# A change to a kernel

A Trainium2 kernel in Tile for eight cores. Each change is traced through the code before it is run; then its result is given, and at the end why.

## The inputs

From the reference program:

~~~python
D_MODEL = 1024
BATCH = 1
SEQ = 2048
DEPTH = 1
MIX_WIDTH = D_MODEL
FOURIER_WIDTH = MIX_WIDTH // 2
FOURIER_GROUPS = 8
FOURIER_GROUP_DIM = FOURIER_WIDTH // FOURIER_GROUPS
HYENA_WIDTH = MIX_WIDTH - FOURIER_WIDTH
HYENA_ORDER = 2
SHORT_CONV = 3
POS_BANDS = 16
POS_EMB_DIM = 1 + 2 * POS_BANDS
FILTER_HIDDEN = 64
FILTER_INNER_LAYERS = 2
N_DIRECTIONS = 2
IN_WIDTH = FOURIER_WIDTH + (HYENA_ORDER + 1) * HYENA_WIDTH
D_FF = 4 * D_MODEL
DECAY_TARGET = 1e-2
FAST_DECAY_PCT = 0.3
SLOW_DECAY_PCT = 1.5
MAX_DECAY = math.log(DECAY_TARGET) / FAST_DECAY_PCT
MIN_DECAY = math.log(DECAY_TARGET) / SLOW_DECAY_PCT
EPS = 1e-5
kernel_name = 'hybrid_fnet_hyena_parallel_block'
_drawn_inputs = setup_float32
def setup_float32(seed: int = 0) -> dict:
    key = jax.random.key(0)
    ks = jax.random.split(key, 20)
    f32 = jnp.float32
    def nrm(k, shape, scale):
        return jax.random.normal(k, shape, f32) * scale
    def gain(k, shape):
        return 1.0 + 0.02 * jax.random.normal(k, shape, f32)
    return {
        'x': jax.random.normal(ks[0], (BATCH, SEQ, D_MODEL), f32),
        'g_mix': gain(ks[1], (DEPTH, D_MODEL)),
        'w_in': nrm(ks[2], (DEPTH, D_MODEL, IN_WIDTH), D_MODEL ** -0.5),
        'conv_w': nrm(ks[3], (DEPTH, SHORT_CONV, (HYENA_ORDER + 1) * HYENA_WIDTH), SHORT_CONV ** -0.5),
        'conv_b': nrm(ks[4], (DEPTH, (HYENA_ORDER + 1) * HYENA_WIDTH), 0.01),
        'filt_w0': nrm(ks[5], (DEPTH, POS_EMB_DIM, FILTER_HIDDEN), POS_EMB_DIM ** -0.5),
        'filt_b0': nrm(ks[6], (DEPTH, FILTER_HIDDEN), 0.1),
        'filt_w_inner': nrm(ks[7], (DEPTH, FILTER_INNER_LAYERS, FILTER_HIDDEN, FILTER_HIDDEN), FILTER_HIDDEN ** -0.5),
        'filt_b_inner': nrm(ks[8], (DEPTH, FILTER_INNER_LAYERS, FILTER_HIDDEN), 0.1),
        'filt_freq': gain(ks[9], (DEPTH, FILTER_HIDDEN)),
        'filt_w_out': nrm(ks[10], (DEPTH, FILTER_HIDDEN, HYENA_ORDER * N_DIRECTIONS * HYENA_WIDTH), FILTER_HIDDEN ** -0.5),
        'long_d': nrm(ks[11], (DEPTH, HYENA_ORDER, HYENA_WIDTH), 0.1),
        'g_fourier': gain(ks[12], (DEPTH, FOURIER_WIDTH)),
        'g_hyena': gain(ks[13], (DEPTH, HYENA_WIDTH)),
        'w_out': nrm(ks[14], (DEPTH, MIX_WIDTH, D_MODEL), MIX_WIDTH ** -0.5),
        'g_mlp': gain(ks[15], (DEPTH, D_MODEL)),
        'w_fc1': nrm(ks[16], (DEPTH, D_MODEL, D_FF), D_MODEL ** -0.5),
        'w_fc2': nrm(ks[17], (DEPTH, D_FF, D_MODEL), D_FF ** -0.5),
        'g_final': gain(ks[18], (D_MODEL,)),
    }
def setup_float32(seed=0):
    import zlib
    import numpy as np
    out = dict(_drawn_inputs(seed))
    spreads = {}
    factors = {'g_fourier': 5.386, 'g_hyena': 5.459, 'g_mlp': 3.789, 'g_final': 2.909}
    for name, (base, spread) in spreads.items():
        noise = np.random.default_rng([zlib.crc32(name.encode()), seed]).standard_normal(out[name].shape)
        drawn = base * np.exp(spread * noise) if base else spread * noise
        out[name] = __import__('jax').numpy.asarray(drawn.astype(out[name].dtype))
    for name, factor in factors.items():
        out[name] = (out[name] * factor).astype(out[name].dtype)
    return out
def setup_inputs():
    return {k: jnp.asarray(v).astype(jnp.bfloat16) for k, v in setup_float32(0).items()}
~~~

## The kernel

This version passes the check below. Parts that the changes do not touch are left out, as marked.

~~~python
import math
import numpy as np
import concourse.bass as bass
from concourse import mybir
from concourse.libnrt import PhysicalAddress
from concourse.replica_groups import get_dma_mask_from_physical, logical_to_physical_core_id
BF = mybir.dt.bfloat16
F16 = mybir.dt.float16
F32 = mybir.dt.float32
ACTF = mybir.ActivationFunctionType
ALU = mybir.AluOpType
GROUPS = [list(range(8))]
CORES = ("core_a", "core_b", "hbm")
MAGIC = 12582912.0
EPS = 1e-5
ARRIVALS = 3 * 16 + 4 * 8
WARM = 9
GENOME = ([
    430, 430, 20730, 7530, 2330, 630, -12170, 4030, 12730, 630, -10170, -1870, 1430, 430, -27070, -13170, 430, 430, -24170,
    -18270, -6370, 12630, 430, -3070, -3970, -970, 2130, 19830, -3670, 2930, 430, 9030, 430, -16870, -6370, 430, 430, 17730,
    16530, -1770, -370, 2130, 11430, 3830, -3670, 1130, 430, 9030, 4730, 12530, 10330, 8930, -3670, -470, 6230, 12130,
    11530, 20030, 9930, -4670, -370, 4430, 430, -26470, -37070, 15830, 4530, -1070, 4930, 37030, -2570, -270, 10830, 3530,
# ... lines 23 to 61 left out
FOLD = {(0, 1, 3), (1, 1, 2), (1, 1, 3)}
NSCR = 20
KEEP = 3
KEEPS = 9
SEND = 2.1
VIA = {(1, 0), (1, 2)}
def input_shard_spec():
    return {
        "x": (None, CORES, None),
        "long_d": (None, None, CORES),
    }
def _block8(m):
    out = np.zeros((16, 8, 16, 8), np.float64)
    for c in range(8):
        out[:, c, :, c] = m
    return out.reshape(128, 128)
def _tables():
# ... lines 79 to 83 left out
    E = np.exp(-2j * np.pi * np.outer(n1, kk) / 256)
# ... lines 85 to 88 left out
    C, S = _block8(f16.real), _block8(-f16.imag)
    G = 2.0**-5
    E2 = np.exp(-2j * np.pi * np.outer(n1, k1) / 128)
    tw2 = np.repeat(np.exp(-2j * np.pi * np.outer(n2, k1) / 2048), 8, axis=0)
    def two(a, b, za=None, zb=None):
        a, b = a.copy(), b.copy().reshape(128, 16, 8)[:, :, ::-1].reshape(128, 128)
        rows = np.arange(128) % 8 == 0
        if za:
            a[rows] = 0
        if zb:
            b[rows] = 0
        return np.concatenate([a, b], axis=1)
# ... lines 101 to 125 left out
    D = np.zeros((64, 64))
# ... lines 127 to 150 left out
def _ap(base, off, dims):
    return bass.AP(base.tensor, base.offset + off, [list(base.ap[0])] + [list(d) for d in dims])
class _Hold:
    def __init__(self, tag):
        self.tag, self.t, self.slot, self.maker, self.users = tag, None, None, None, []
class _Op:
    def __init__(self, n, alts, fn, at):
        self.n, self.alts, self.fn, self.at = n, alts, fn, at
        self.deps, self.succ, self.new, self.use = [], [], [], []
        self.keep, self.tail = 1, 0.0
        self.start = self.end = self.eng = None
class Plan:
    SAME, CROSS, WINDOW = .13, .2, .12
    def __init__(self, slots, clock):
        self.slots, self.clock, self.ops = slots, dict(clock), []
        self.free = {t: [0.0] * len(v) for t, v in slots.items()}
        self.clock["X"] = 0.0
        self.holds, self.goal, self.clock0 = [], [], clock["T"]
    def hold(self, tag, slot=None, tile=None, at=0.0):
        h = _Hold(tag)
        self.holds.append(h)
        if tile is not None:
            h.slot, h.t = slot, tile
            self.free[tag][slot] = None
            h.at = at
        return h
# ... lines 177 to 194 left out
    def plan(self, genome):
# ... lines 196 to 207 left out
        SAME, CROSS = self.SAME, self.CROSS
# ... lines 209 to 287 left out
def kernel(tc, ins, outs):
    import ml_dtypes
    nc = tc.nc
    V, A, G, T, SY = nc.vector, nc.scalar, nc.gpsimd, nc.tensor, nc.sync
# ... lines 292 to 298 left out
    NA = cA_np.shape[1]
# ... lines 300 to 305 left out
    with tc.sbuf_pool(name="pers", bufs=1) as PP, tc.psum_pool(name="ps", bufs=4) as PS:
        BK = [PS.tile([128, 512], F32, name=f"bank{i}", tag=f"bank{i}", bufs=1) for i in range(8)]
        turn = {"a": 0, "b": 0}
        def bank(name, tag, dt=F32, n=512):
            tag = {"c": "a"}.get(tag, tag)
            i = turn[tag]
            turn[tag] = i + 1
            t = BK[5 + i % 3] if tag == "a" else BK[(i + 4) % 5]
            return t if dt == F32 else t[:].bitcast(dt)
        x = PP.tile([128, 2, 1024], BF, name="x")
        yT = PP.tile([128, 8, 2, 128], BF, name="yT")
        xT = PP.tile([128, 8, 2, 128], BF, name="xT", tag="hT")
        ident = PP.tile([128, 320], BF, name="ident")
        gv = PP.tile([128, 3, 8], BF, name="gv")
        gvf = PP.tile([128, 3, 8], F32, name="gvf")
        st = PP.tile([128, 40], F32, name="st")
        wout = PP.tile([128, 8, 1024], BF, name="wout", tag="w16")
        x1 = PP.tile([128, 2, 1024], F32, name="x1")
        big = lambda n: PP.tile([128, 8192], BF, name=n, tag="w1", bufs=4)
        mhalf = PP.tile([128, 16], F32, name="mhalf")
        gate = PP.tile([1, 64], BF, name="gate")
        G.memset(mhalf[:], -0.5)
        epst = PP.tile([128, 1], F32, name="epst")
        G.memset(epst[:], EPS)
        A.activation(st[:, 39:40], mhalf[:, 0:1], ACTF.Sin)
        def rstd(dst, src, n):
            G.tensor_scalar(out=dst, in0=src, scalar1=1.0 / n, scalar2=EPS, op0=ALU.mult, op1=ALU.add)
            G.tensor_tensor(out=dst, in0=dst, in1=mhalf[:, 0:dst.shape[-1]], op=ALU.pow)
        def rstd_act(dst, src, n):
            A.activation(dst, src, ACTF.Sqrt, scale=1.0 / n, bias=epst[:, 0:1])
            V.reciprocal(out=dst, in_=dst)
        FPC = tc.sbuf_pool(name="front", bufs=1)
        FP = FPC.__enter__()
        cA = FP.tile([128, NA], F16, name="cA")
        eN = FP.tile([128, 32, 128], F16, name="eN")
# ... lines 341 to 350 left out
        W0 = FP.tile([128, 3, 128], BF, name="W0")
        fb = FP.tile([128, 4], BF, name="fb")
        fbf = FP.tile([128, 8], F32, name="fbf")
        wos = FP.tile([64, 4, 64], BF, name="wos")
        wo = FP.tile([128, 2, 2, 2, 64], BF, name="wo")
        ldv = FP.tile([8, 16], BF, name="ldv")
        ldf = FP.tile([128, 16], F32, name="ldf")
        cwr = FP.tile([128, 256], BF, name="cwr")
        cwf = FP.tile([128, 8], F32, name="cwf")
        brow = FP.tile([128, 256], BF, name="brow")
        ones = FP.tile([128, 128], BF, name="ones")
        f32s = FP.tile([128, 128], F32, name="f32s")
        RT = FP.tile([128, 2, 3, 128], BF, name="RT")
        H = FP.tile([128, 8, 130], F16, name="H")
        H0 = FP.tile([128, 128], F16, name="H0")
        Pt = [FP.tile([128, 2052], BF, name=f"Pt{i}") for i in range(2)]
        wi = ins["w_in"][0]
        xs = FP.tile([128, 2, 1024], BF, name="xs", tag="sq", bufs=2)
        dg = FP.tile([128, 2, 128], F16, name="dg")
# ... lines 370 to 379 left out
        def load_win(win, col):
            for t, c in col:
                for q in range(4):
                    SY.dma_start(out=win[:].rearrange("p (k t c) -> p k t c", k=8, t=2)[:, 2 * q:2 * q + 2, t],
                                 in_=wi[q * 256:(q + 1) * 256, c:c + 512].rearrange("(k p) c -> p k c", p=128))
# ... lines 385 to 392 left out
        G.dma_start(out=wos[:], in_=ins["filt_w_out"][0].rearrange("a (e c) -> a e c", c=512)[:, :, own])
# ... lines 394 to 411 left out
        def open_exchange(dst):
            cm = tc.collective(replica_groups=GROUPS, shared_outs=[dst], sems=1)
            opened[:] = [cm, cm.__enter__(), dst]
        def exchange(src, pat):
            cm, cc, dst = opened
            (recv,) = cc.sems
            inc = cc.remote_dma_broadcast_einops(dst, src, remote_sem=recv, rearrange=pat)
            cc.wait_inc(recv, inc, acquire=[dst])
            cm.__exit__(None, None, None)
        landing = lambda i: Pt[i][:, 2:2050].rearrange("p (r f) -> p r f", r=8)
        def send(i):
            exchange(srcs[i].rearrange("p (s f) -> p s f", s=8), "R p S f -> S p R f")
        def mm_in(i, t, j, k, out_):
            c0 = k * 1024 + t * 512 + j * 128
            T.matmul(out_, lhsT=(winA, winB)[i][:, c0:c0 + 128], rhs=xT[:, k].rearrange("p b q -> p (b q)"), start=(k == 0), stop=(k == 7))
        def load_after(src, loads):
            first = SY.dma_start(out=gate[0:1, 0:src.shape[-1]], in_=src)
            with tc.issue_after(first.ins):
                loads()
        w1 = []
        def load_w1(q, h):
            if h == 0:
                w1.append(big(f"w1_{q}"))
            SY.dma_start(out=w1[q][:, h * 4096:(h + 1) * 4096].rearrange("p (k f) -> p k f", k=4),
                         in_=ins["w_fc1"][0, h * 512:(h + 1) * 512, q * 1024:(q + 1) * 1024].rearrange("(k p) f -> p k f", p=128))
        H2 = [FP.tile([128, 1024], F16, name=f"H2{j}", tag="h2", bufs=2) for j in range(2)]
# ... lines 438 to 451 left out
        E_ = mybir.EngineType
        order = tc.manual_schedule(engines={E_.PE, E_.DVE, E_.Activation, E_.Pool})
        order.__enter__()
        wz = FP.tile([128, 448], BF, name="wz")
# ... lines 456 to 459 left out
        A.activation(xs[:, 0], x[:, 0], ACTF.Square, accum_out=st[:, 0:1])
        V.scalar_tensor_tensor(out=xs[:, 1], in0=x[:, 1], scalar=1.0, in1=x[:, 1], op0=ALU.mult, op1=ALU.mult, accum_out=st[:, 1:2])
        rstd(st[:, 2:4], st[:, 0:2], 1024)
        rest_pool()
# ... lines 464 to 467 left out
        V.tensor_copy(fbf[64:128, 0:4], fb[0:64])
        V.tensor_scalar(out=fbf[:, 4:5], in0=fbf[:, 3:4], scalar1=1.0 / (2 * math.pi), scalar2=None, op0=ALU.mult)
        for j in range(3):
            V.tensor_mul(fbf[:, 5 + j:6 + j], fbf[:, j:j + 1], fbf[:, 4:5])
        def load_mid():
            SY.dma_start(out=cA[:, NA1:NA], in_=d_cA[:, NA1:NA])
            SY.dma_start(out=eN[:].rearrange("p a b -> p (a b)"), in_=d_eN[:, :])
            SY.dma_start(out=gv[:, 1], in_=ins["g_mlp"][0].rearrange("(k p) -> p k", p=128))
            SY.dma_start(out=gv[:, 2, 0:4], in_=ins["g_fourier"][0].rearrange("(k p) -> p k", p=128))
            SY.dma_start(out=gv[:, 2, 4:8], in_=ins["g_hyena"][0].rearrange("(k p) -> p k", p=128))
        def load_mid2():
            for k in range(2):
                SY.dma_start(out=wout[:, k * 4:k * 4 + 4], in_=ins["w_out"][0, k * 512:(k + 1) * 512].rearrange("(k p) d -> p k d", p=128))
            load_w1(0, 0)
            load_w1(0, 1)
        ENG = {"T": T, "V": V, "A": A, "G": G}
        flat = lambda t: t[:].rearrange("p a b c -> p (a b c)")
        pair = lambda t: t[:].rearrange("p (a b c) -> p a b c", a=2, b=2)
        s16 = FP.tile([128, 2, 16], F32, name="s16")
        ssb = FP.tile([128, 16], F32, name="ssb")
        Kr = FP.tile([128, 2, 8, 128], BF, name="Kr")
        Ki = FP.tile([128, 2, 8, 128], BF, name="Ki")
        Z = [FP.tile([128, 2, 8, 16, 8], BF, name=f"Z{i}") for i in range(2)]
        Yf = FP.tile([128, 16, 64], BF, name="Yf")
        R2 = [PP.tile([128, 8, 128], BF, name=f"R{i}") for i in range(2)]
        Pf = FP.tile([128, 8, 2, 128], BF, name="Pf")
        Yh = FP.tile([128, 16, 64], BF, name="Yh")
        z1 = FP.tile([128, 8, 16, 8], BF, name="z1")
        Qs = [[FP.tile([128, 32, 32], BF, name=f"Q{c}") for c in range(2)]] * 2
        sqt = [FP.tile([128, 2048], BF, name=f"sq{d}", tag="sq", bufs=2) for d in range(2)]
        scr = [FP.tile([128, 512], BF, name=f"scr{i}") for i in range(NSCR)]
        L = Plan({"p": BK, "s": scr}, {"T": 4.4, "V": 5.85, "A": 4.6, "G": 9.7})
        op = L.op
        def copy(e, dst, src):
            A.activation(dst, src, ACTF.Copy) if e == "A" else ENG[e].tensor_copy(dst, src)
        L.free["p"][4] = 4.4
        dgs = [op({"V": .17}, lambda e, b=b: V.tensor_scalar(out=dg[:, b], in0=ident[:, 0:128], scalar1=st[:, 2 + b:3 + b], scalar2=None, op0=ALU.mult), at=5.85) for b in range(2)]
        gvx = op({"V": .07}, lambda e: V.tensor_copy(gvf[:, 0], gv[:, 0]), at=6.27)
        xev = []
        for k2 in range(4):
            h = L.hold("p")
            def xm(e, k2=k2, h=h):
                for k in range(2):
                    for b in range(2):
                        c0 = (k2 * 2 + k) * 128
                        T.matmul(h.t[:, (k * 2 + b) * 128:(k * 2 + b + 1) * 128], lhsT=x[:, b, c0:c0 + 128], rhs=dg[:, b], start=True, stop=True)
            m = op({"T": .24}, xm, deps=dgs, new=[h], keep=KEEP)
            for kk in (2 * k2, 2 * k2 + 1):
                def xv(e, kk=kk, h=h):
                    src = h.t[:, (kk % 2) * 256:(kk % 2) * 256 + 256]
                    dst = xT[:, kk].rearrange("p b q -> p (b q)")
                    if e == "A":
                        A.activation(dst, src, ACTF.Copy, scale=gvf[:, 0, kk:kk + 1])
                    else:
                        V.tensor_scalar(out=dst, in0=src, scalar1=gvf[:, 0, kk:kk + 1], scalar2=None, op0=ALU.mult)
                xev.append(op({"A": .36, "V": .40}, xv, use=[h], deps=[m, gvx]))
        sins = [None, None]
        for j in range(3):
            for hh in range(2):
# ... lines 527 to 530 left out
                def fuo(e, j=j, c=c, h=h):
                    if e == "A":
                        A.activation(fu[:, c], h.t[:], ACTF.Identity, scale=fbf[:, 4:5], bias=fbf[:, 5 + j:6 + j])
                    else:
                        V.tensor_scalar(out=fu[:, c], in0=h.t[:], scalar1=fbf[:, 4:5], scalar2=fbf[:, 5 + j:6 + j], op0=ALU.mult, op1=ALU.add)
                uo = op({"A": .67, "V": .72}, fuo, use=[h], deps=[m], at=5.85)
                def fro(e, c=c):
                    V.tensor_scalar(out=fr[:, c], in0=fu[:, c], scalar1=MAGIC, scalar2=None, op0=ALU.add)
                    V.scalar_tensor_tensor(out=fr[:, c], in0=fr[:, c], scalar=MAGIC, in1=fu[:, c], op0=ALU.subtract, op1=ALU.subtract)
                ro = op({"V": 1.06}, fro, deps=[uo])
                def fso(e, j=j, c=c, hh=hh):
                    if j < 2:
                        A.activation(H2[j][:, c], fr[:, c], ACTF.Sin, scale=-6.283185)
                    else:
                        A.activation(H[:, hh * 4:hh * 4 + 4, 0:128], fr[:, c].rearrange("p (a b) -> p a b", a=4), ACTF.Sin, scale=-6.283185)
# ... lines 546 to 550 left out
            def vmm(e, k=k):
                for j in range(4):
                    mm_in(0, 1, j, k, pvh[j].t[:, 0:256])
            vk = op({"T": .525}, vmm, deps=[xev[k]] + ([vk] if k else []), at=7.05 + .8 * (k // 2), keep=6 if k == 0 else 1,
                    **({"new": pvh} if k == 0 else {"use": pvh}))
        def evac(i, t, j, src, u, e):
            sv = srcs[i].rearrange("p (s q b) -> p s q b", s=8, b=2)
            dst = sv[64 * t:64 * t + 64, 2 * j + u].rearrange("p q b -> p b q")
            copy(e, dst, src[64 * u:64 * u + 64, 0:256].rearrange("p (b q) -> p b q", b=2))
# ... lines 560 to 565 left out
            def mm(e, q):
                for k in range(8):
                    mm_in(i, t, q, k, h.t[:, (q % 2) * 256:(q % 2) * 256 + 256])
# ... lines 569 to 582 left out
            cpw.append(op({"V": .135}, lambda e, h_=h_: V.tensor_copy(wo[64 * h_:64 * h_ + 64, h_].rearrange("p d o c -> p o d c"), wos[:].rearrange("p (o d) c -> p o d c", o=2)), at=6.0))
        cph = op({"V": .07}, lambda e: V.tensor_copy(H0[:, 0:1], H[:, 0, 0:1]), deps=[h_ready])
        cpf = op({"V": .14}, lambda e: V.tensor_copy(f32s[:], ident[:, 192:320]), at=6.0)
        hk = {0: [], 1: []}
        hkd = {(o, d): [] for o in range(2) for d in range(2)}
        for d in range(2):
            for qt in range(4):
# ... lines 590 to 597 left out
                for o in range(2):
                    def tap(e, o=o, d=d, qt=qt, src=(hx if via else h)):
                        ENG[e].tensor_tensor(out=_ap(Hk[d], o * 1024 + qt * 32, [[128, 8], [8, 4], [1, 8]]),
                                             in0=_ap(src.t[:], o * 64, [[8, 8], [128, 4], [1, 8]]),
                                             in1=_ap(dec, d * 1024 + qt * 32, [[128, 8], [8, 4], [1, 8]]), op=ALU.mult)
                    x_ = op({"V": .2, "G": .56} if via else {"V": .335}, tap, use=[hx if via else h], deps=[m])
                    hk[o].append(x_)
                    hkd[o, d].append(x_)
        SD = [e2[:, 4096:6144], e2[:, 6144:8192]]
        sdd = {}
        for o in range(2):
            for q in range(2):
                c = slice(o * 1024 + q * 512, o * 1024 + q * 512 + 512)
                sdd[o, q] = [op({"V": .335, "G": 1.12}, lambda e, c=c, r=r: ENG[e].tensor_tensor(out=SD[r][:, c], in0=Hk[0][:, c], in1=Hk[1][:, c], op=(ALU.add, ALU.subtract)[r]),
                                deps=hk[o]) for r in range(2)]
        sqs = []
        for d in range(2):
            for o in range(2):
                for q in range(2):
                    def sq(e, d=d, o=o, q=q):
                        c = slice(o * 1024 + q * 512, o * 1024 + q * 512 + 512)
                        if e == "A":
                            A.activation(sqt[d][:, c], Hk[d][:, c], ACTF.Square)
                        else:
                            ENG[e].tensor_tensor(out=sqt[d][:, c], in0=Hk[d][:, c], in1=Hk[d][:, c], op=ALU.mult)
                    sqs.append(op({"A": .52, "V": .335, "G": 1.1}, sq, deps=hkd[o, d]))
        ph1, ph2 = L.hold("p"), L.hold("p")
        def ssmm(e):
            for i in range(16):
                for d in range(2):
                    T.matmul(ph1.t[:, i:i + 1], lhsT=sqt[d][:, i * 128:(i + 1) * 128], rhs=ones[:, 0:1], start=(d == 0), stop=(d == 1))
        def s_c(e):
            T.matmul(ph2.t[:, 0:16], lhsT=f32s[:], rhs=ssb[:], start=True, stop=True)
            T.matmul(ph2.t[:, 16:32], lhsT=f32s[:], rhs=ldf[:], start=True, stop=True)
        cpl = op({"V": .08}, lambda e: V.tensor_copy(ldf[0:8, :], ldv[:]), at=16.2)
        ssm = op({"T": .75}, ssmm, deps=sqs, new=[ph1])
        ssc = op({"V": .08}, lambda e: V.tensor_copy(ssb[:], ph1.t[:, 0:16]), use=[ph1], deps=[ssm])
        smm = op({"T": .17}, s_c, deps=[ssc, cpl, cpf], new=[ph2])
        s1_ = op({"V": .08}, lambda e: V.tensor_copy(s16[:, 1], ph2.t[:, 16:32]), use=[ph2], deps=[smm])
# ... lines 637 to 641 left out
        def pcw(e):
            for i in range(2):
                T.matmul(phc.t[:, i * 4:i * 4 + 4], lhsT=cwr[:, i * 128:(i + 1) * 128], rhs=ident[:, 0:4], start=True, stop=True)
        cwm = op({"T": .06}, pcw, new=[phc], at=16.2)
        cwc = op({"V": .07}, lambda e: V.tensor_copy(cwf[:], phc.t[:, 0:8]), use=[phc], deps=[cwm])
        rt = {0: [], 1: [op({"V": .09}, lambda e: V.tensor_copy(RT[0:64, 1, 1, 0:64], ident[0:64, 128:192]), at=10.0)]}
        for j in range(3):
            rt[0].append(op({"V": .155, "G": .6}, lambda e, j=j: ENG[e].tensor_scalar(out=RT[:, 0, 2 - j], in0=ident[:, 0:128], scalar1=cwf[:, j:j + 1], scalar2=None, op0=ALU.mult), deps=[cwc]))
            rt[1].append(op({"V": .155, "G": .42}, lambda e, j=j: ENG[e].tensor_scalar(out=RT[64:128, 1, 2 - j, 64:128], in0=ident[64:128, 64:128], scalar1=cwf[64:128, 4 + j:5 + j], scalar2=None, op0=ALU.mult), deps=[cwc]))
        for t in range(2):
            for j2 in range(2):
# ... lines 653 to 655 left out
        def tmm(i, qt, pz):
            c0, w = 64 * i, 128 - 64 * i
            v4 = pz[:].rearrange("p (q c) -> p q c", q=4)
            T.matmul(v4[:, :, c0:128], lhsT=ones[:], rhs=brow[:, i * 128 + c0:(i + 1) * 128].unsqueeze(1).to_broadcast([128, 4, w]),
                     start=True, stop=False)
            for s in range(-1, 5):
                tap = _ap(Pt[i][:], 2 + 4 * qt + s, [[16, 128]])
                if i and 0 <= s < 4:
                    T.matmul(v4[:, s, 0:64], lhsT=tap, rhs=RT[:, 1, 1, 0:64], start=False, stop=False)
                q0, q1 = max(s - 1, 0), min(s + 1, 3)
                T.matmul(v4[:, q0:q1 + 1, c0:128], lhsT=tap, rhs=RT[:, i, q0 - s + 1:q1 - s + 2, c0:128], start=False, stop=(s == 4))
# ... lines 667 to 672 left out
        def front(mm, dur, deps, tr, ti, dest=None, fold=False):
# ... lines 674 to 677 left out
            def tw(e, dst, t_):
                ENG[e].tensor_tensor(out=g4(dst), in0=g4(ub), in1=_ap(t_, 0, [[0, 4], [1, 128]]), op=ALU.mult)
            a = op({"V": .34, "G": 1.12}, lambda e: tw(e, ta, tr), use=[ub], deps=[u], new=[ta], keep=3)
            b = op({"V": .34, "G": 1.12}, lambda e: tw(e, tb, ti), use=[ub], deps=[u], new=[tb], keep=2)
# ... lines 682 to 684 left out
            P = L.hold("s")
            def mkP(e):
                d_ = dest if dest is not None else pair(P.t)
                W = ENG[e]
                p4 = lambda h: pair(h.t)
                W.tensor_tensor(out=d_[:, :, 0], in0=p4(ta)[:, :, 0], in1=p4(tb)[:, :, 1], op=ALU.subtract)
                W.tensor_tensor(out=d_[:, :, 1], in0=p4(ta)[:, :, 1], in1=p4(tb)[:, :, 0], op=ALU.add)
            p = op({"V": .40, "G": 1.25}, mkP, use=[ta, tb], deps=[a, b], new=[] if dest is not None else [P])
            return P, p
        def w2(P, p):
            px = L.hold("p")
            if isinstance(P, tuple):
                def mmf(e):
                    a4, b4 = pair(P[0].t), pair(P[1].t)
                    for part, seq in enumerate(((("C", a4, 0), ("S", a4, 1), ("S", b4, 0), ("mC", b4, 1)),
                                                (("C", a4, 1), ("mS", a4, 0), ("C", b4, 0), ("S", b4, 1)))):
                        for n, (w, t, r) in enumerate(seq):
                            T.matmul(px.t[:, part * 256:part * 256 + 256], lhsT=ct(w), rhs=t[:, :, r], start=(n == 0), stop=(n == 3))
                return px, op({"T": 1.06}, mmf, use=list(P), deps=list(p), new=[px], keep=1)
            def mm(e):
                P4 = pair(P.t)
                T.matmul(px.t[:, 0:256], lhsT=ct("C"), rhs=P4[:, :, 0], start=True, stop=False)
                T.matmul(px.t[:, 0:256], lhsT=ct("S"), rhs=P4[:, :, 1], start=False, stop=True)
                T.matmul(px.t[:, 256:512], lhsT=ct("C"), rhs=P4[:, :, 1], start=True, stop=False)
                T.matmul(px.t[:, 256:512], lhsT=ct("mS"), rhs=P4[:, :, 0], start=False, stop=True)
            return px, op({"T": .53}, mm, use=[P], deps=[p], new=[px], keep=1)
        kdone = {}
        def spec(o, s):
            def mm(pu):
                for g in range(2):
                    cg = s * 2 + g
                    for r in range(2):
                        T.matmul(pu[:, g * 256 + r * 128:g * 256 + r * 128 + 128], lhsT=SD[r][:, (o * 8 + cg) * 128:(o * 8 + cg + 1) * 128],
                                 rhs=ct(("Cs", "Ss")[r]), start=True, stop=True)
# ... lines 719 to 721 left out
            for g in range(2):
                cg = s * 2 + g
                i = o * 8 + cg
                def ev(e, part, g=g, cg=cg, i=i):
                    src = px.t[:, part * 256 + g * 128:part * 256 + (g + 1) * 128]
                    dst = (Kr, Ki)[part][:, o, cg]
                    if e == "A":
                        if part == 0:
                            A.activation(dst, src, ACTF.Identity, scale=s16[:, 0, i:i + 1], bias=s16[:, 1, i:i + 1])
                        else:
                            A.activation(dst, src, ACTF.Copy, scale=s16[:, 0, i:i + 1])
                    elif part == 0:
                        V.tensor_scalar(out=dst, in0=src, scalar1=s16[:, 0, i:i + 1], scalar2=s16[:, 1, i:i + 1], op0=ALU.mult, op1=ALU.add)
                    else:
                        V.tensor_scalar(out=dst, in0=src, scalar1=s16[:, 0, i:i + 1], scalar2=None, op0=ALU.mult)
                kd.append(op({"A": .345, "V": .22}, lambda e, ev=ev: ev(e, 0), use=[px], deps=[m] + norm))
                kd.append(op({"A": .25, "V": .20}, lambda e, ev=ev: ev(e, 1), use=[px], deps=[m] + norm))
# ... lines 739 to 743 left out
        def conv(o, s):
            ch = s // 2
            zs = Z[0][:, 1] if o == 0 else z1[:]
            def mm(pu):
                for g in range(2):
                    T.matmul(pu[:, g * 256:(g + 1) * 256], lhsT=zs[:, s * 2 + g].rearrange("p n c -> p (n c)"),
                             rhs=ct("E"), start=True, stop=True)
# ... lines 751 to 754 left out
            def km(e, dst, K):
                ENG[e].tensor_tensor(out=dst.t[:].rearrange("p (r a) -> p r a", r=2), in0=xb.t[:].rearrange("p (r a) -> p r a", r=2),
                                     in1=_ap(K[:, o, s * 2:s * 2 + 2], 0, [[0, 2], [1, 256]]), op=ALU.mult)
            a = op({"V": .34, "G": 1.12}, lambda e: km(e, tc_, Kr), use=[xb], deps=[x_] + kdone[o, s], new=[tc_], keep=3)
            b = op({"V": .34, "G": 1.12}, lambda e: km(e, td, Ki), use=[xb], deps=[x_] + kdone[o, s], new=[td], keep=2)
            def mkY(e):
                W = ENG[e]
                h2 = lambda h: h.t[:].rearrange("p (r a) -> p r a", r=2)
                W.tensor_tensor(out=h2(Y)[:, 0], in0=h2(tc_)[:, 0], in1=h2(td)[:, 1], op=ALU.subtract)
                W.tensor_tensor(out=h2(Y)[:, 1], in0=h2(tc_)[:, 1], in1=h2(td)[:, 0], op=ALU.add)
            y = op({"V": .40, "G": 1.25}, mkY, use=[tc_, td], deps=[a, b], new=[Y])
            pq = L.hold("p")
            def qm(e):
                Y4 = pair(Y.t)
                for g in range(2):
                    T.matmul(pq.t[:, g * 256:(g + 1) * 256], lhsT=Y4[:, 0, g], rhs=ct("Ya"), start=True, stop=False)
                    T.matmul(pq.t[:, g * 256:(g + 1) * 256], lhsT=Y4[:, 1, g], rhs=ct("Yb"), start=False, stop=True)
            q = op({"T": .53}, qm, use=[Y], deps=[y], new=[pq], at=27.4)
            Q = Qs[o][ch]
            return op({"A": .48, "V": .60}, lambda e: copy(e, Q[:].rearrange("p n (g c) -> p g n c", g=4)[:, s % 2 * 2:s % 2 * 2 + 2],
                                                            pq.t[:].rearrange("p (g n c) -> p g n c", g=2, n=32)), use=[pq], deps=[q])
        def gate_out(o, ch, qs):
            Q, pw = Qs[o][ch], L.hold("p")
            def mm(e):
                for n2 in range(16):
                    for r in range(2):
                        T.matmul(pw.t[:, n2 * 32:(n2 + 1) * 32], lhsT=eN[:, n2 * 2 + r], rhs=Q[:, r * 16 + n2], start=(r == 0), stop=(r == 1))
            m = op({"T": .85}, mm, deps=qs + [eNr], new=[pw], keep=1)
            def ev(e):
                gt = Z[0][:, 0] if o == 0 else Z[1][:, 1]
                dst = z1[:, ch * 4:ch * 4 + 4] if o == 0 else Yh[:, :, ch * 32:ch * 32 + 32].rearrange("p n (g c) -> p g n c", g=4)
                V.tensor_tensor(out=dst, in0=pw.t[:].rearrange("p (n g c) -> p g n c", n=16, g=4), in1=gt[:, ch * 4:ch * 4 + 4], op=ALU.mult)
            return op({"V": .62}, ev, use=[pw], deps=[m] + zr[o])
        eNr = op({"X": 8.0}, lambda e: load_after(Pt[0][0:1, 2:66], load_mid), deps=[snd0])
# ... lines 789 to 795 left out
            def mm(pu, s=s):
                for g in range(2):
                    T.matmul(pu[:, g * 256:(g + 1) * 256], lhsT=Z[1][:, 0, s * 2 + g].rearrange("p n c -> p (n c)"),
                             rhs=ct("E2"), start=True, stop=True)
# ... lines 800 to 803 left out
            def mm(e, g2=g2, pf=pf):
                for g in (2 * g2, 2 * g2 + 1):
                    pre = "s" if g == 0 else "g"
                    seq = [(0, 0, 0), (0, 1, 1), (1, 1, 2), (1, 0, 3)]
                    for n, (c, r, w) in enumerate(seq):
                        T.matmul(pf.t[:, (g % 2) * 256:(g % 2) * 256 + 256], lhsT=Pf[:, c * 4 + g, r], rhs=ct(pre + str(w)), start=(n == 0), stop=(n == 3))
# ... lines 810 to 819 left out
        gvc = op({"V": .1}, lambda e: V.tensor_copy(gvf[:, 1:3], gv[:, 1:3]), at=33.0)
        sc0 = FP.tile([128, 2, 8, 64], BF, name="sc", tag="sc", bufs=2)
        sj0 = FP.tile([128, 2, 8, 64], BF, name="sj", tag="sj", bufs=1)
        rv0 = R2[0][:].rearrange("p r (l c) -> p l r c", l=2)
        q0 = [op({"A": .32}, lambda e, l=l: A.activation(sj0[:, l], rv0[:, l], ACTF.Square, accum_out=st[:, 4 + l:5 + l]), deps=[sndf]) for l in range(2)]
        q1 = op({"A": .17}, lambda e: A.activation(st[:, 4:6], st[:, 4:6], ACTF.Sqrt, scale=1.0 / 512, bias=epst[:, 0:1]), deps=q0 + [tbl])
        q2 = op({"V": .17}, lambda e: V.reciprocal(out=st[:, 4:6], in_=st[:, 4:6]), deps=[q1])
        q3 = [op({"V": .34}, lambda e, l=l: V.tensor_scalar(out=sc0[:, l], in0=rv0[:, l], scalar1=st[:, 4 + l:5 + l], scalar2=None, op0=ALU.mult), deps=[q2]) for l in range(2)]
        pth = L.hold("p")
        def tp(e):
            pt = pth.t[:].bitcast(BF)
            for kt in range(4):
                for l in range(2):
                    T.transpose(pt[:, (kt * 2 + l) * 128:(kt * 2 + l + 1) * 128],
                                sc0[:, l, 2 * kt:2 * kt + 2].rearrange("p r c -> p (r c)"), ident[:, 0:128])
        q4 = op({"T": .6}, tp, deps=q3, new=[pth], keep=KEEP)
        q5 = []
        for kt in range(4):
            def yv(e, kt=kt):
                src = pth.t[:].bitcast(BF)[:, kt * 256:(kt + 1) * 256].rearrange("p (k q b) -> p k q b", k=2, b=2)
                dst = yT[:, kt].rearrange("p b (k q) -> p k q b", k=2)
                g = gvf[:, 2, kt:kt + 1]
                if e == "A":
                    A.activation(dst, src, ACTF.Copy, scale=g)
                else:
                    V.tensor_scalar(out=dst, in0=src, scalar1=g, scalar2=None, op0=ALU.mult)
            q5.append(op({"A": .36, "V": .33}, yv, use=[pth], deps=[q4, gvc]))
        pofs = {}
        for b in range(2):
            for h_ in range(2):
                po = L.hold("p")
                def om(e, b=b, h_=h_, po=po):
                    for k in range(4):
                        T.matmul(po.t[:], lhsT=yT[:, k, b], rhs=wout[:, k, h_ * 512:(h_ + 1) * 512], start=(k == 0), stop=(k == 3))
                m = op({"T": 1.06}, om, deps=q5 + [wor], new=[po], keep=KEEP)
                pofs[b, h_] = op({"V": .61}, lambda e, b=b, h_=h_, po=po: V.tensor_tensor(out=x1[:, b, h_ * 512:(h_ + 1) * 512], in0=po.t[:], in1=x[:, b, h_ * 512:(h_ + 1) * 512], op=ALU.add), use=[po], deps=[m])
        snd2 = op({"G": SEND}, lambda e: exchange(Yh[:].rearrange("p (b l) c -> p b (l c)", b=8), "R (S a) b f -> S (a b) R f"),
                  deps=[gated[1, 0], gated[1, 1], sndf])
        sc1 = FP.tile([128, 2, 8, 64], BF, name="sc", tag="sc", bufs=2)
        rv1 = R2[1][:].rearrange("p r (l c) -> p l r c", l=2)
        x1b = FP.tile([128, 2, 1024], BF, name="x1b", tag="sq", bufs=2)
        hT = PP.tile([128, 8, 2, 128], BF, name="hmT", tag="hT")
        cs = [op({"V": .22}, lambda e, r=r: V.tensor_copy(sc1[:, :, r:r + 4], rv1[:, :, r:r + 4]), deps=[snd2]) for r in (0, 4)]
        q0 = [op({"A": .32}, lambda e, l=l: A.activation(sj0[:, l], rv1[:, l], ACTF.Square, accum_out=st[:, 6 + l:7 + l]), deps=[snd2] + [q1]) for l in range(2)]
        q1 = op({"A": .19}, lambda e: A.activation(st[:, 6:8], st[:, 6:8], ACTF.Sqrt, scale=1.0 / 512, bias=epst[:, 0:1]), deps=q0 + [tbl])
        rsq = op({"V": .1}, lambda e: V.reciprocal(out=st[:, 6:8], in_=st[:, 6:8]), deps=[q1])
        pt1 = L.hold("p")
        tpo = []
        for kp in range(2):
            def tp1(e, kp=kp):
                pt = pt1.t[:].bitcast(BF)
                for kt in (2 * kp, 2 * kp + 1):
                    for l in range(2):
                        T.transpose(pt[:, (kt * 2 + l) * 128:(kt * 2 + l + 1) * 128],
                                    sc1[:, l, 2 * kt:2 * kt + 2].rearrange("p r c -> p (r c)"), ident[:, 0:128])
            tpo.append(op({"T": .3}, tp1, deps=[cs[kp]], **({"use": [pt1]} if kp else {"new": [pt1]})))
        yv1 = []
        for kt in range(4):
            def yv(e, kt=kt):
                src = pt1.t[:].bitcast(BF)[:, kt * 256:(kt + 1) * 256]
                dst = yT[:, 4 + kt].rearrange("p b q -> p (b q)")
                g = gvf[:, 2, 4 + kt:5 + kt]
                if e == "A":
                    A.activation(dst, src, ACTF.Copy, scale=g)
                else:
                    V.tensor_scalar(out=dst, in0=src, scalar1=g, scalar2=None, op0=ALU.mult)
            yv1.append(op({"A": .36, "V": .26}, yv, use=[pt1], deps=[tpo[kt // 2], gvc]))
        hts, full = [], []
        for b in range(2):
            hp = L.hold("p")
            for h_ in range(2):
                po, hs = L.hold("p"), slice(h_ * 512, (h_ + 1) * 512)
                def om(e, b, hs, po, ks):
                    for k in ks:
                        T.matmul(po.t[:], lhsT=yT[:, k, b], rhs=wout[:, k, hs], start=(k == 4), stop=(k == 7))
                m0 = op({"T": .53}, lambda e, b=b, hs=hs, po=po: om(e, b, hs, po, (4, 5)), deps=yv1[:2] + [wor], new=[po])
                m1 = op({"T": .53}, lambda e, b=b, hs=hs, po=po: om(e, b, hs, po, (6, 7)), deps=yv1[2:] + [m0], use=[po])
                def addx(e, dst, b=b, hs=hs, po=po):
                    V.scalar_tensor_tensor(out=dst[:, b, hs], in0=po.t[:], scalar=st[:, 6 + b:7 + b], in1=x1[:, b, hs], op0=ALU.mult, op1=ALU.add)
                xa = op({"V": .66}, lambda e, f=addx: f(e, x1b), use=[po], deps=[m1, rsq, pofs[b, h_]])
                def htm(e, b=b, h_=h_, hp=hp):
                    pt = hp.t[:].bitcast(BF)
                    for k in range(h_ * 4, h_ * 4 + 4):
                        T.transpose(pt[:, k * 128:(k + 1) * 128], x1b[:, b, k * 128:(k + 1) * 128], ident[:, 0:128])
                hm_ = op({"T": .28}, htm, deps=[xa], **({"use": [hp]} if h_ else {"new": [hp]}))
                for k in range(h_ * 4, h_ * 4 + 4):
                    def hv(e, k=k, b=b, hp=hp):
                        src = hp.t[:].bitcast(BF)[:, k * 128:(k + 1) * 128]
                        if e == "A":
                            A.activation(hT[:, k, b], src, ACTF.Copy, scale=gvf[:, 1, k:k + 1])
                        else:
                            V.tensor_scalar(out=hT[:, k, b], in0=src, scalar1=gvf[:, 1, k:k + 1], scalar2=None, op0=ALU.mult)
                    hts.append(op({"A": .26, "V": .19}, hv, use=[hp], deps=[hm_, gvc]))
                    hts[-1].tail = 10.0 + 2.2 * (1 - b)
                full.append((addx, po))
        for f, po in full:
            op({"V": .66}, lambda e, f=f: f(e, x1), use=[po], deps=[xa])
        op({"X": 0.0}, lambda e: load_after(R2[0][0:1, 0, 0:64], lambda: load_w1(1, 0)), deps=[sndf])
        L.goal = [(o, 2.2 * (i < 8)) for i, o in enumerate(hts)]
        def keep_busy(slot):
            T.matmul(BK[slot][:, 0:448], lhsT=wz[:, 0:128], rhs=wz[:], start=True, stop=True)
        L.emit(GENOME, keep_busy)
        order.__exit__(None, None, None)
        FPC.__exit__(None, None, None)
        with tc.sbuf_pool(name="back", bufs=1, reuse_waits="tile") as BP:
            gfin = BP.tile([128, 1024], BF, name="gfin")
            w2t = [BP.tile([128, 8, 1024], BF, name=f"w2_{q}") for q in range(4)]
            def load_w2():
                for q, h in ((1, 1), (2, 0), (2, 1), (3, 0), (3, 1)):
                    load_w1(q, h)
                for q in range(4):
                    for h in range(2):
                        SY.dma_start(out=w2t[q][:, h * 4:h * 4 + 4],
                                     in_=ins["w_fc2"][0, q * 1024 + h * 512:q * 1024 + (h + 1) * 512, :].rearrange("(k p) d -> p k d", p=128))
                SY.dma_start(out=gfin[:], in_=ins["g_final"][:].unsqueeze(0).to_broadcast([128, 1024]))
            load_after(R2[1][0:1, 0, 0:64], load_w2)
            for b in range(2):
                sj = BP.tile([128, 1024], BF, name="sjb", tag="sjb", bufs=1)
                A.activation(sj[:], x1[:, b], ACTF.Square, accum_out=st[:, 8 + b:9 + b])
            V.tensor_scalar(out=st[:, 8:10], in0=st[:, 8:10], scalar1=1.0 / 1024, scalar2=EPS, op0=ALU.mult, op1=ALU.add)
            V.reciprocal(out=st[:, 8:10], in_=st[:, 8:10])
            aT = PP.tile([128, 32, 256], BF, name="aT", tag="w16")
            for f2 in range(16):
                if f2 != 1:
                    pm = bank("pm1", "ab"[f2 % 2])
                if f2 in (0, 1):
                    for b, g2 in ((0, 0), (0, 1), (1, 0), (1, 1)) if f2 == 0 else ():
                        if b == 0 and g2 == 1:
                            pm_b = bank("pm1", "b")
                        tgt = pm_b if g2 else pm
                        for f in range(2):
                            for k in range(8):
                                c0 = k * 1024 + (g2 * 2 + f) * 128
                                T.matmul(tgt[:, f * 256 + b * 128:f * 256 + b * 128 + 128], lhsT=w1[0][:, c0:c0 + 128],
                                         rhs=hT[:, k, b], start=(k == 0), stop=(k == 7))
                    if f2:
                        pm = pm_b
                else:
                    for f in range(2):
                        fb_ = f2 * 2 + f
                        for k in range(8):
                            c0 = k * 1024 + (fb_ % 8) * 128
                            T.matmul(pm[:, f * 256:(f + 1) * 256], lhsT=w1[fb_ // 8][:, c0:c0 + 128],
                                     rhs=hT[:, k].rearrange("p b q -> p (b q)"), start=(k == 0), stop=(k == 7))
                rl = BP.tile([128, 512], BF, name="rl", bufs=3)
                A.activation(rl[:], pm[:], ACTF.Relu)
                V.scalar_tensor_tensor(out=aT[:, f2 * 2:f2 * 2 + 2].rearrange("p a b -> p (a b)"), in0=pm[:], scalar=0.0, in1=rl[:], op0=ALU.max, op1=ALU.mult)
            def gather(dst, ob, n):
                w = 1024 // n
                with tc.collective(replica_groups=GROUPS, shared_outs=[dst], sems=n, alternate_barrier_sems=True) as cc:
                    for arm in tc.SwitchCoreId([E_.Pool], n=128):
                        me = arm.logical % 8
                        root = PhysicalAddress.from_phys(logical_to_physical_core_id(arm.logical - me, arm.pa.node_id), arm.pa.node_id)
                        if me == 0:
                            cc.wait_entry_barrier(synchronizes=[dst])
                        for k in range(n):
                            cols = slice(k * w, (k + 1) * w)
                            if me:
                                cc.remote_dma(dst[:, me - 1, cols], ob[:, cols], remote_sem=cc.sems[k], pid=root.pnc, routing_id=root.rid,
                                              dma_engine_mask=get_dma_mask_from_physical(arm.pa.phys, root.phys))
                            else:
                                cc.wait_inc(cc.sems[k], ARRIVALS, acquire=[dst[:, :, cols]])
            yS = BP.tile([128, 8, 128], BF, name="yS")
            G.memset(yS[:], 0.0)
            gas = []
            for b in range(2):
                ga = big(f"ga{b}")
                G.memset(ga[:, 0:7168], 0.0)
                gas.append(ga[:, 0:7168].rearrange("p (r f) -> p r f", r=7))
            def block_tail(b, ps, rs, part_last, xg, ob, n):
                A.activation(rs, part_last, ACTF.Sqrt, scale=1.0 / 1024, bias=rs)
                V.reciprocal(out=rs, in_=rs)
                for k in range(4):
                    cols = slice(k * 256, (k + 1) * 256)
                    if k % 2:
                        A.activation(ob[ps, cols], xg[ps, cols], ACTF.Copy, scale=rs)
                    else:
                        V.tensor_scalar(out=ob[ps, cols], in0=xg[ps, cols], scalar1=rs, scalar2=None, op0=ALU.mult)
                gav = gas[b][ps]
                gather(gav, ob[ps], n)
                w = 1024 // n
                rows = out[0].rearrange("(r p two) d -> p two r d", r=8, two=2)[ps, b]
                SY.dma_start(out=rows[:, 0], in_=ob[ps])
                for k in range(n):
                    SY.dma_start(out=rows[:, 1:8, k * w:(k + 1) * w], in_=gav[:, :, k * w:(k + 1) * w])
            order = tc.manual_schedule(engines={E_.PE})
            order.__enter__()
            turn["a"] = turn["b"] = 0
            late = []
            for blk, (b, p0, p1) in enumerate(((0, 0, 128), (1, 0, 64), (1, 64, 128))):
                ps = slice(p0, p1)
                ob = BP.tile([128, 1024], BF, name="ob", bufs=3)
                xg = BP.tile([128, 1024], F32, name="xg", bufs=2)
                sj = BP.tile([128, 1024], BF, name="sjb", tag="sjb", bufs=1)
                c = 12 + 6 * blk
                part, rs = st[ps, c:c + 4], st[ps, c + 4:c + 5]
                ends = (512, 896, 1024) if b else (512, 1024)
                def finish(h, c0, c1, y, b=b, ps=ps, part=part, rs=rs, sj=sj, xg=xg, ob=ob, ends=ends, p_end=p1):
                    hs = slice(c0, c1)
                    V.scalar_tensor_tensor(out=x1[ps, b, hs], in0=y, scalar=st[ps, 8 + b:9 + b], in1=x1[ps, b, hs], op0=ALU.mult, op1=ALU.add)
                    A.activation(sj[ps, hs], x1[ps, b, hs], ACTF.Square, accum_out=part[:, h:h + 1])
                    if c1 < 1024:
                        if h == 0:
                            V.tensor_scalar(out=rs, in0=part[:, 0:1], scalar1=1.0 / 1024, scalar2=EPS, op0=ALU.mult, op1=ALU.add)
                        else:
                            V.scalar_tensor_tensor(out=rs, in0=part[:, h:h + 1], scalar=1.0 / 1024, in1=rs, op0=ALU.mult, op1=ALU.add)
                    if h != 1 or c1 == 1024:
                        gs = slice(512, 1024) if h == 2 else hs
                        V.tensor_tensor(out=xg[ps, gs], in0=x1[ps, b, gs], in1=gfin[ps, gs], op=ALU.mult)
                    if c1 == 1024:
                        block_tail(b, ps, rs, part[:, len(ends) - 1:len(ends)], xg, ob, 4 if p_end == 128 and b else 2)
                c0 = 0
                for h, c1 in enumerate(ends):
                    pm = bank("pm2", "ab"[(h + blk) % 2])
                    if b == 0:
                        for f in range(32):
                            T.matmul(pm[:, 0:c1 - c0], lhsT=aT[:, f, 0:128],
                                     rhs=w2t[f // 8][:, f % 8, c0:c1], start=(f == 0), stop=(f == 31))
                        finish(h, c0, c1, pm[:, 0:c1 - c0])
                    else:
                        d0, d1 = c0 // 128, c1 // 128
                        for d in range(d0, d1):
                            for f in range(32):
                                T.matmul(pm[:, (d - d0) * 64:(d - d0) * 64 + 64], lhsT=w2t[f // 8][:, f % 8, d * 128:(d + 1) * 128],
                                         rhs=aT[:, f, 128 + p0:128 + p1], start=(f == 0), stop=(f == 31))
                                if d == d0 and f == (31 if d1 > d0 + 1 else 19) and late:
                                    late.pop()()
                        A.activation(yS[:, d0:d1, ps], pm[:, 0:(d1 - d0) * 64].rearrange("p (d t) -> p d t", t=64), ACTF.Copy)
                        def turn_back(h=h, c0=c0, c1=c1, d0=d0, d1=d1, ps=ps, blk=blk, finish=finish):
                            pt = bank("pyt", "ba"[(h + blk) % 2], BF, 1024)
                            for d in range(d0, d1):
                                T.transpose(pt[:, (d - d0) * 128:(d - d0 + 1) * 128], yS[:, d], ident[:, 0:128])
                            finish(h, c0, c1, pt[ps, 0:c1 - c0])
                        late.append(turn_back)
                    c0 = c1
            late.pop()()
            order.__exit__(None, None, None)
~~~

## The check

Each version is built for the chip and then run in the instruction-level simulator with its race detector on. The run must end, and the outputs must be finite and agree with the reference within bounds. A version can fail by a data race, a semaphore race, a deadlock, NaN or inf, wrong values, a read of memory that it has not written, or a refusal by the build. The simulator fills memory that was never written with NaN and refuses most reads of bytes that still belong to an earlier tile. Tile gives a tile its slot at its first write; tiles of one tag take their slots in the order in which the code first writes them, while other ready work may be reordered; a deadlock over slots is found when the kernel is built.

## Change 1, to the kernel above

~~~diff
--- before.py
+++ after.py
@@ -1022,7 +1022,7 @@
                         if h == 0:
                             V.tensor_scalar(out=rs, in0=part[:, 0:1], scalar1=1.0 / 1024, scalar2=EPS, op0=ALU.mult, op1=ALU.add)
                         else:
-                            V.scalar_tensor_tensor(out=rs, in0=part[:, h:h + 1], scalar=1.0 / 1024, in1=rs, op0=ALU.mult, op1=ALU.add)
+                            (G if p_end == 128 else V).scalar_tensor_tensor(out=rs, in0=part[:, h:h + 1], scalar=1.0 / 1024, in1=rs, op0=ALU.mult, op1=ALU.add)
                     if h != 1 or c1 == 1024:
                         gs = slice(512, 1024) if h == 2 else hs
                         V.tensor_tensor(out=xg[ps, gs], in0=x1[ps, b, gs], in1=gfin[ps, gs], op=ALU.mult)
~~~

### Trace

1. The diff has one hunk, in `finish`, in the `else` branch taken when `c1 < 1024` and `h != 0`. The op `rs = part[:, h:h+1] * (1/1024) + rs` goes to `G` (Pool) when `p_end == 128`, otherwise to `V`. It touches two [P, 1] fp32 columns of `st`. Tags, PSUM banks, shapes and indices do not change.

2. Which trips take Pool? The blocks are (0, 0, 128), (1, 0, 64) and (1, 64, 128), and `ends = (512, 896, 1024) if b else (512, 1024)`.
 - Block 0 has `p_end=128`. At h=0 it takes the `if h == 0` arm, and h=1 has c1=1024, so the branch is never entered.
 - Block 1 has `p_end=64`; h=1 with c1=896 stays on V.
 - Block 2 has `p_end=128`; h=1 with c1=896 goes to Pool.
 - Exactly one instruction moves. `p_end=p1` is bound as a default, so the deferred `turn_back` call sees its own block's value.

3. Are the operands in a legal memory? For block 2, c = 12 + 12 = 24, so `part = st[64:128, 24:28]` and `rs = st[64:128, 28:29]`. `st` is `PP.tile([128, 40], F32)`, in SBUF. The op reads column 25 and column 28 and writes column 28. The PSUM operand `y` is read only by the preceding V instruction. The Trainium skill's PSUM page forbids Pool any PSUM access, and this op has none. Partitions 64 to 127 belong to Q7 cores 4 to 7, for both inputs and the output.

4. Is the instruction form legal on Pool? Printed Pool arithmetic uses `tensor_scalar` and `tensor_tensor`, with mult, add and pow; no printed line issues `scalar_tensor_tensor` on `G`. The op takes two SBUF tensors and one immediate. The Trainium skill does not say whether Pool implements this form or the build refuses it. This stays open as a risk; no printed line proves a refusal.

5. Are both inputs written before the read? Column 25 comes from `A.activation(sj[ps, hs], x1[ps, b, hs], ACTF.Square, accum_out=part[:, h:h + 1])` at h=1. Column 28 comes from `V.tensor_scalar(out=rs, in0=part[:, 0:1], ...)` at h=0. The names and slices are unchanged. Tile records the ACT-to-Pool and V-to-Pool dependences on `st` and emits the semaphores.

6. Who consumes the result? `A.activation(rs, part_last, ACTF.Sqrt, scale=1.0 / 1024, bias=rs)` in the h=2 `block_tail`, then `V.reciprocal`. The first is now a Pool-to-ACT dependence on column 28, again tracked. Pool instruction order is not needed for it: the wait is on completion of the producer. The next Pool work, block 2's `gather`, reads `ob`, which follows the reciprocal.

7. Can Pool's queue make a cycle? Suppose Pool holds the gathers of blocks 0 and 1 ahead of the new op. On core 0 of the group, block 1's gather reaches `cc.wait_inc(cc.sems[k], ARRIVALS, ...)`. The arrivals come from `cc.remote_dma(...)` on seven peers, which needs each peer's block 1 `ob`. That `ob` depends on block 1's `rs`, computed on V. It does not depend on block 2's `rs` on any core. After the arrivals core 0 passes on and runs the new op. On a peer, the new op follows its block 1 sends, which wait on core 0's readiness for block 1, again earlier work. None of these edges leads from block 1 back to block 2's `rs`, so the wait ends.

8. Can PE or a pool slot close a loop instead? `xg` has bufs=2, `ob` bufs=3 and `sjb` bufs=1. Block 2's `xg` takes block 0's slot, whose readers are the four scaling ops before the gather. Block 2's tiles are released by ACT, V, Pool and DMA work that never waits on a later block. PE runs `turn_back` transposes into `pt`, and the last bank reader is V's add into `x1`, before the moved op. PE therefore does not wait on `rs`.

9. Does the collective's counting alter? `sems=n` and `ARRIVALS = 3 * 16 + 4 * 8` = 80 are unaffected: the new op issues no remote increment. It is traced in h=1 of block 2, outside `with tc.collective`, hence outside the core switch. No new wait on a collective semaphore appears.

10. Values: 1/1024 is a power of two, so the product is exact, and one fp32 add follows. Both engines receive fp32 columns and write fp32. `EPS` is already in `rs` from h=0. No NaN source is added.

11. Weighing: race, deadlock and value suspicions close. The riskiest new access is Pool's read-modify-write of `st[64:128, 28:29]`, closed by Tile's dependence to the `Sqrt` activation reading `bias=rs`. The remaining doubt is a build refusal of this form on Pool, which nothing printed establishes. The forecast is a pass, with a refusal as the main alternative.

Verdict before the run: it passes the check (chance of passing: 57 in 100).

### Result

The version was refused by the build.

~~~text
ValueError: I-2905: Engine Pool is invalid for TensorScalarPtr instruction. Must be DVE. A scalar_tensor_tensor runs only on the Vector engine (DVE), and the compiler refuses the program. Use nc.vector.scalar_tensor_tensor
~~~

## Trying a fix

Step 4 raised this fault as an open risk. The message's `scalar_tensor_tensor` on Pool is the changed line, which picks `G` in block 2 at h=1. The repair keeps that update on Pool but builds it from `tensor_scalar` and `tensor_tensor`, the two forms `rstd` issues there.

~~~diff
--- before.py
+++ after.py
@@ -1023,5 +1023,9 @@
                             V.tensor_scalar(out=rs, in0=part[:, 0:1], scalar1=1.0 / 1024, scalar2=EPS, op0=ALU.mult, op1=ALU.add)
                         else:
-                            (G if p_end == 128 else V).scalar_tensor_tensor(out=rs, in0=part[:, h:h + 1], scalar=1.0 / 1024, in1=rs, op0=ALU.mult, op1=ALU.add)
+                            if p_end == 128:
+                                G.tensor_scalar(out=part[:, h:h + 1], in0=part[:, h:h + 1], scalar1=1.0 / 1024, scalar2=0.0, op0=ALU.mult, op1=ALU.add)
+                                G.tensor_tensor(out=rs, in0=part[:, h:h + 1], in1=rs, op=ALU.add)
+                            else:
+                                V.scalar_tensor_tensor(out=rs, in0=part[:, h:h + 1], scalar=1.0 / 1024, in1=rs, op0=ALU.mult, op1=ALU.add)
                     if h != 1 or c1 == 1024:
                         gs = slice(512, 1024) if h == 2 else hs
~~~

Both Pool forms appear in `rstd`. Column 25 of `st` is scaled in place, and nothing else reads it, since `part_last` is column 26. Scaling by 1/1024 and adding 0.0 keep the value. All operands start at partition 64, so each Pool core reads what it wrote. Tile orders the two ops and the later `Sqrt`. The remaining risk is Pool's order around the gathers, which the refusal kept from being run. Chance of passing: 88 in 100.

The patched version passed the check.

The run confirms that the build accepts both Pool forms and that the values and ordering hold in the simulator; the patched version was not run on a chip. The patch cures the fault for the check and keeps block 2's update on Pool. It gives up the single instruction: two now do the work, and column 25 of `st` is overwritten with its scaled value. The try's words that scaling and adding 0.0 "keep the value" hold only for the scaled product: the scaling itself changes the column, and the added 0.0 then leaves the product as it is. No other printed line issues `scalar_tensor_tensor` on `G`.

## Why change 1 failed

The deciding rule is the one the message states: an instruction form must be one that its engine accepts, and a `scalar_tensor_tensor` is accepted only on the Vector engine. Legal memories and dtypes do not lift it. Before the change the line was protected because it was issued on `V` for every block; one instruction moved to Pool was enough for the refusal.

On a chip. The build refuses this version, so no program exists and nothing reaches a chip.

The trace in hindsight. Step 4 is the one that went wrong. It asked the deciding question, noted that "no printed line issues `scalar_tensor_tensor` on `G`", then left it open, and step 11 put a pass first. The printed code gave stronger evidence than was used. Every printed `scalar_tensor_tensor` is written on `V`. The ops with an engine choice including "G", such as `tap`, `tw`, `mkP` and `km`, use `tensor_tensor`, the `rt` ops use `tensor_scalar`, and `fro`, which contains a `scalar_tensor_tensor`, is offered only {"V": 1.06}. `rstd` on Pool uses `tensor_scalar` and `tensor_tensor`, the two forms with which the patched version passed.

Step 7 is also inaccurate: it treats `cc.wait_inc(cc.sems[k], ARRIVALS, ...)` as something at which Pool waits. By default it executes nothing and holds no engine; this core's later accesses to the buffers in `acquire=` wait. Its conclusion of no cycle does not need that wait, and the patched version, with its Pool update in the same place, ran to the end. Step 2's count of one moved instruction is right.

Two smaller slips did not decide the result. Step 3 gives partitions 64 to 127 to Q7 cores 4 to 7, but in a Pool compute instruction the cores are counted from the start partition of the operand, so an operand of 64 partitions that starts at 64 is served by cores 0 to 3. Step 4's list of Pool operations, mult, add and pow, leaves out subtract, which `mkP`, `mkY` and the `sdd` ops use and which may run on "G".

To carry over. When a change moves an instruction to another engine, check that the engine accepts that instruction form, not only its memories and dtypes; a `scalar_tensor_tensor` must stay on the Vector engine. If the kernel never issues the form on that engine although it offers the engine for other forms, weigh that as evidence of a refusal.
